# A change to a kernel

A Trainium2 kernel in Tile. Each change is traced through the code before it is run; then its result is given, and at the end why.

## The inputs

From the reference program:

~~~python
D_MODEL = 1024
BATCH = 1
SEQ = 512
DEPTH = 1
PLE_DIM = 256
DN_HEADS = 4
DN_HEAD_DIM = 128
DN_WIDTH = DN_HEADS * DN_HEAD_DIM
CONV_WIDTH = 4
CHUNK = 64
DA_HEADS = 4
DA_HEAD_DIM = 64
DA_V_DIM = 2 * DA_HEAD_DIM
DA_QK_WIDTH = DA_HEADS * 2 * DA_HEAD_DIM
DA_WIDTH = DA_HEADS * DA_V_DIM
Q_BLOCK = 128
N_GROUPS = 4
EXPERTS_PER_GROUP = 4
N_EXPERTS = N_GROUPS * EXPERTS_PER_GROUP
TOP_K_IN_GROUP = 2
EXPERT_FF = 256
IN_SIZES = (3 * DN_WIDTH, DN_WIDTH, DN_HEADS, DN_HEADS, DA_QK_WIDTH, DA_QK_WIDTH, DA_WIDTH, 2 * D_MODEL)
IN_DIM = sum(IN_SIZES)
LN_EPS = 1e-5
RMS_EPS = 1e-6
kernel_name = 'hybrid_deltanet_diffattn_hmoe_deepnorm'
_first_inputs = setup_inputs
_narrow_inputs = setup_inputs
~~~

The reference program's inputs, by name, type and shape:

~~~text
x: float32 [1, 512, 1024]
p: float32 [1, 1, 512, 256]
emb_ln_g: float32 [1024]
emb_ln_b: float32 [1024]
w_in: float32 [1, 1024, 5640]
b_in: float32 [1, 5640]
conv_w: float32 [1, 4, 1536]
dn_a_log: float32 [1, 4]
dn_dt_bias: float32 [1, 4]
dn_norm_w: float32 [1, 128]
w_dn_o: float32 [1, 512, 1024]
da_lq1: float32 [1, 64]
da_lk1: float32 [1, 64]
da_lq2: float32 [1, 64]
da_lk2: float32 [1, 64]
da_subln_w: float32 [1, 128]
w_da_o: float32 [1, 512, 1024]
w_out: float32 [1, 1024, 1024]
ln1_g: float32 [1, 1024]
ln1_b: float32 [1, 1024]
w_router_group: float32 [1, 1024, 4]
b_router_group: float32 [1, 4]
w_router_expert: float32 [1, 1024, 16]
b_router_expert: float32 [1, 16]
w_exp_gate: float32 [1, 16, 1024, 256]
w_exp_up: float32 [1, 16, 1024, 256]
w_exp_down: float32 [1, 16, 256, 1024]
w_ple_gate: float32 [1, 1024, 1024]
b_ple_gate: float32 [1, 1024]
w_ple_proj: float32 [1, 256, 1024]
ln2_g: float32 [1, 1024]
ln2_b: float32 [1, 1024]
~~~

## The kernel

This version passes the check below. Parts that the changes do not touch are left out, as marked.

~~~python
import math
from contextlib import ExitStack, contextmanager
import concourse.bass as bass
import concourse.tile as tile
from concourse import mybir
from concourse._compat import with_exitstack
F32 = mybir.dt.float32
F32R = mybir.dt.float32r
BF16 = mybir.dt.bfloat16
I32 = mybir.dt.int32
AF = mybir.ActivationFunctionType
OP = mybir.AluOpType
AX = mybir.AxisListType
PSUM = bass.MemoryType.PSUM
DRAM = bass.MemoryType.DRAM
S = 512
D = 1024
NT = 4
NE = 16
ALPHA = 2.0 ** 0.25
LN_EPS = 1e-5
RMS_EPS = 1e-6
LAM_INIT = 0.8 - 0.6 * math.exp(-0.3 * 0)
BIG = 1e30
PGW = (262, 262, 262, 258)
PW = 504
C_EMBG, C_EMBB, C_BIN, C_CONV, C_DNW, C_SUB = 0, 8, 16, 56, 104, 105
NCOL = 106
R_ALOG, R_DT, R_LQ, R_LK = 0, 4, 8, 136
R_BB, R_BPG = 264, 784
R_EG, R_EB, R_G1, R_B1, R_G2, R_B2 = 1828, 2852, 3876, 4900, 5924, 6948
NROW = 7972
K_ID, K_U, K_ONE, K_CAP, K_M1, K_M2, K_IOTA, K_PID = 0, 128, 256, 384, 512, 576, 640, 768
K_DESC = 773
K_DIST = 780
NCST = 780 + 512
NKEEP = 780
NB, NM, NM2, NX, NY = 19, 13, 7, 3, 2
LOADS, SPLITS, PGL, AHEAD, PRE, LSLOPE, LMIN = 7, 2, 8, 3, 4, 0.5, 3
def steps(gen):
    for _ in gen:
        pass
def weave(main, side, per):
    n = 0
    live = True
    for _ in main:
        n += 1
        if live and n % per == 0:
            live = next(side, None) is not None
    for _ in side:
        pass
@with_exitstack
def block_kernel(ctx, tc, x, pT, wA, wB, wO, wM, wPG, wPP, wE, wD, cols, rows, consts, out):
    nc = tc.nc
    PE, DVE, ACT, POOL = nc.tensor, nc.vector, nc.scalar, nc.gpsimd
    cp = ctx.enter_context(tc.tile_pool(name="cp", bufs=1))
    bp = ctx.enter_context(tc.tile_pool(name="bp", bufs=NB))
    sp = ctx.enter_context(tc.tile_pool(name="sp", bufs=3))
    mps = ExitStack()
    mp = mps.enter_context(tc.tile_pool(name="mp", bufs=NM))
    pg = ctx.enter_context(tc.tile_pool(name="pg", bufs=3, space=PSUM))
    pt = ctx.enter_context(tc.tile_pool(name="pt", bufs=5, space=PSUM))
    dp = ctx.enter_context(tc.tile_pool(name="dp", bufs=1, space=DRAM))
    n_tiles = [0]
    mids = [mp]
    def nm(base):
        n_tiles[0] += 1
        return f"{base}_{n_tiles[0]}"
    def big(shape, dt=F32, name="big"):
        return bp.tile([128] + list(shape), dt, name=nm(name), tag="B")
    def mid(shape, dt=F32, name="mid"):
        return mids[-1].tile([128] + list(shape), dt, name=nm(name), tag="M")
    def small(w, dt=F32, name="small"):
        return cp.tile([128, w], dt, name=nm(name))
    def tiny(w, name, dt=F32):
        return sp.tile([128, w], dt, name=name, tag="tiny4")
    def bank(name="ps"):
        return pt.tile([128, 512], F32, name=nm(name), tag="T")
    def gbank(name="pg"):
        return pg.tile([128, 512], F32, name=nm(name), tag="G")
    def h4(ap):
        return ap.rearrange("p (h d) -> p h d", h=4)
    def bc(ap2, n):
        return ap2.rearrange("p (h o) -> p h o", o=1).to_broadcast([128, 4, n])
    def row_ap(off, n):
        return bass.AP(tensor=rows.tensor, offset=rows.offset + off, ap=[[0, 128], [1, n]])
    @contextmanager
    def strict(*engines):
        traced = nc.cur_bb.bb.instructions
        n0 = len(traced)
        yield
        for eng in engines:
            mine = [i for i in traced[n0:] if i.engine == eng.engine]
            for a_, b_ in zip(mine, mine[1:]):
                tc.add_manual_dep(b_, a_.name, mybir.DependencyInfo(mybir.DependencyClass.NoSync, mybir.DependencyReason.DATA),
                                  reason="program order")
    def behind(eng):
        return tc.issue_after(next(i for i in reversed(nc.cur_bb.bb.instructions) if i.engine == eng.engine))
    cst = cp.tile([128, NKEEP], F32, name="cst")
    emb = big([2, 1024], name="emb")
    xt = [big([2, 1024], name="x") for _ in range(2)]
    ptile = big([2, 512], name="ptile")
    def load_x(t):
        nc.sync.dma_start(xt[t // 2][:, t % 2, :], x[t * 128:(t + 1) * 128, :])
    load_x(0)
    nc.sync.dma_start(cst[:, 0:K_CAP], consts[:, 0:K_CAP])
    nc.sync.dma_start(ptile, pT)
    col = cp.tile([128, NCOL], F32, name="col")
    ident = cst[:, K_ID:K_ID + 128]
    upper = cst[:, K_U:K_U + 128]
    ones = cst[:, K_ONE:K_ONE + 128]
    cap = cst[:, K_CAP:K_CAP + 128]
    iota = cst[:, K_IOTA:K_IOTA + 128]
    pid = cst[:, K_PID:K_PID + 4]
    dummy = cst[:, K_PID + 4:K_PID + 5]
    desc = cst[:, K_DESC:K_DESC + 4]
    half = cp.tile([128, 32], F32, name="half")
    POOL.memset(half[:, :16], -0.5)
    POOL.memset(half[:, 16:], 0.5)
    junk = cp.tile([128, 128], F32, name="junk")
    def pool_pow(out_ap, in_ap, n, neg=True):
        e = half[:, 0:n] if neg else half[:, 16:16 + n]
        POOL.tensor_tensor(out_ap, in_ap, e, op=OP.pow)
    stream = [("PP", 0, wPP, [2, 1024])]
    for c in range(2):
        stream.append(("B", c, wB[c], [8, 260]))
    for c in range(12):
        stream.append(("A", c, wA[c], [8, 256]))
    for a in range(2):
        for j in range(2):
            stream.append(("A", 12 + 4 * a + 2 * j, wA[12 + 4 * a + 2 * j], [8, 256]))
            stream.append(("A", 13 + 4 * a + 2 * j, wA[13 + 4 * a + 2 * j], [8, 256]))
            stream.append(("O", (a, j), wO[a, j], [4, 512]))
    for c in range(4):
        stream.append(("M", c, wM[c], [4, 512]))
    for c in range(3):
        stream.append(("PG", c, wPG[c], [8, 262]))
    for e in range(NE):
        stream.append(("E", (e, 0), wE[e, 0], [4, 512]))
        stream.append(("E", (e, 1), wE[e, 1], [4, 512]))
        if e:
            stream.append(("D", e - 1, wD[e - 1], [2, 1024]))
        if e == 4 - PRE:
            stream.append(("PG", 3, wPG[3], [8, 262]))
    stream.append(("D", NE - 1, wD[NE - 1], [2, 1024]))
    where = {(k, i): n for n, (k, i, _, _) in enumerate(stream)}
    raw, parts = {}, {}
    nload, nsplit = [0], [0]
    def flat(ap, nd):
        return ap if nd == 2 else ap.rearrange("p a b -> p (a b)")
    def load_to(n):
        while nload[0] < min(n, len(stream)):
            i = nload[0]
            k, _, src, shp = stream[i]
            raw[i] = big(shp, name="w" + k)
            nc.sync.dma_start(flat(raw[i], 3), flat(src, 3))
            nload[0] += 1
    def split_to(n):
        while nsplit[0] < min(n, 2 * len(stream)):
            i, j = divmod(nsplit[0], 2)
            k, _, _, shp = stream[i]
            load_to(i + 1)
            n2, w = shp[0] // 2, shp[1]
            r = raw[i][:, j * n2:(j + 1) * n2, :]
            hl = big([2, n2, w], F32R, name="s" + k)
            ACT.activation(hl[:, 0], r, AF.Copy)
            DVE.tensor_tensor(hl[:, 1], r, hl[:, 0].bitcast(F32), op=OP.subtract)
            parts[i, j] = hl
            if j:
                raw.pop(i)
            nsplit[0] += 1
    def weights(kind, idx, loads=3, splits=2):
        n = where[kind, idx]
        n2 = stream[n][3][0] // 2
        load_to(n + 1 + loads)
        def get(k, sl=slice(None)):
            j, kk = divmod(k, n2)
            split_to(2 * n + j + 1 + splits)
            hl = parts[n, j]
            return hl[:, 0, kk, sl], hl[:, 1, kk, sl]
        return get
    def mm3(ps, n, term):
        for i in range(n):
            (lh, ll), (rh, rl) = term(i)
            PE.matmul(ps, lh, rh, start=i == 0, stop=False)
            PE.matmul(ps, lh, rl, start=False, stop=False)
            PE.matmul(ps, ll, rh, start=False, stop=i == n - 1)
            yield 1
    load_to(1)
    nc.sync.dma_start(emb.rearrange("p a b -> p (a b)"), row_ap(R_EG, 2048))
    load_x(1)
    load_x(2)
    load_x(3)
    load_to(3)
    nc.sync.dma_start(col, cols)
    nc.sync.dma_start(cst[:, K_CAP:], consts[:, K_CAP:NKEEP])
    rw = small(R_LQ, name="rw")
    nc.sync.dma_start(rw, row_ap(0, R_LQ))
    bb = [mid([260], name="bb") for _ in range(2)]
    for i in range(2):
        nc.sync.dma_start(bb[i], row_ap(R_BB + 260 * i, 260))
    ppd = dp.tile([S, D], F32, name="ppd")
    pth = big([2, 512], F32R, name="pth")
    ptl = big([2, 512], F32R, name="ptl")
    def split_p():
        ACT.activation(pth, ptile, AF.Copy)
        DVE.tensor_tensor(ptl, ptile, pth.bitcast(F32), op=OP.subtract)
    def ple_proj():
        w = weights("PP", 0, loads=2, splits=0)
        po = [big([2, 1024], name="PPo") for _ in range(2)]
        for t in range(NT):
            tq = slice(t * 128, (t + 1) * 128)
            for nh in range(2):
                ps = gbank()
                sl = slice(nh * 512, (nh + 1) * 512)
                yield from mm3(ps, 2, lambda k: ((pth[:, k, tq], ptl[:, k, tq]), w(k, sl)))
                ACT.activation(po[t // 2][:, t % 2, sl], ps, AF.Copy, scale=0.5 / ALPHA)
            nc.sync.dma_start(ppd[tq, :], po[t // 2][:, t % 2, :])
    hTh = [big([4, 512], F32R, name="hTh") for _ in range(2)]
    hTl = [big([4, 512], F32R, name="hTl") for _ in range(2)]
    h0d = dp.tile([S, D], F32, name="h0d")
    def row_stats(src, r, eps):
        st = sp.tile([128, 2, 6], F32, name="bnst")
        mv = sp.tile([128, 2], F32, name="bnmv", tag="tiny4")
        for i in range(2):
            DVE.bn_stats(st[:, i, :], src[:, i * 512:(i + 1) * 512])
        DVE.bn_aggr(mv, st)
        ve = tiny(1, "bnve")
        DVE.tensor_scalar(ve, mv[:, 1:2], eps, None, op0=OP.add)
        pool_pow(r, ve, 1)
        return mv[:, 0:1]
    rstd0 = small(4, name="rstd0")
    def affine(ht, mu, r, gb):
        DVE.scalar_tensor_tensor(ht, ht, mu, gb[:, 0, :], op0=OP.subtract, op1=OP.mult)
        DVE.scalar_tensor_tensor(ht, ht, r, gb[:, 1, :], op0=OP.mult, op1=OP.add)
    def norm_rows(ht, r, gb, eps=LN_EPS):
        affine(ht, row_stats(ht, r, eps), r, gb)
    def turn_rows(ht, hh, hl, tq):
        for kk in range(2):
            ps = bank("psh")
            for k in range(4):
                PE.transpose(ps[:, k * 128:(k + 1) * 128], ht[:, (kk * 4 + k) * 128:(kk * 4 + k + 1) * 128], ident)
            ACT.activation(hh[kk][:, :, tq], h4(ps), AF.Copy)
            DVE.tensor_tensor(hl[kk][:, :, tq], h4(ps), hh[kk][:, :, tq].bitcast(F32), op=OP.subtract)
    def x_rows(t):
        return xt[t // 2][:, t % 2, :]
    def stats0(t):
        return row_stats(x_rows(t), rstd0[:, t:t + 1], LN_EPS)
    def keep0(t):
        nc.sync.dma_start(h0d[t * 128:(t + 1) * 128, :], x_rows(t))
    def turn0(t):
        turn_rows(x_rows(t), hTh, hTl, slice(t * 128, (t + 1) * 128))
    nmu0 = small(4, name="nmu0")
    ss0 = small(4, name="ss0")
    def sums0(t):
# ... lines 256 to 264 left out
        DVE.tensor_tensor(nmu, nmu, rs, op=OP.mult)
        ACT.activation(x_rows(t), x_rows(t), AF.Identity, bias=nmu, scale=rs)
        POOL.tensor_tensor(x_rows(t), x_rows(t), emb[:, 0, :], op=OP.mult)
        yield 1
    def shifted0(t):
        DVE.tensor_tensor(x_rows(t), x_rows(t), emb[:, 1, :], op=OP.add)
    def hk(k):
        return hTh[k // 4][:, k % 4, :], hTl[k // 4][:, k % 4, :]
    def cut(pair, tq):
        return pair[0][:, tq], pair[1][:, tq]
    ple = ple_proj()
    def ple_steps(n):
        for _ in range(n):
            next(ple, None)
# ... lines 279 to 316 left out
    VB = big([4, 520], name="VB")
    def vda(c, t):
        w = weights("B", c)
        ps = gbank()
        tq = slice(t * 128, (t + 1) * 128)
        steps(mm3(ps[:, :260], 8, lambda k: (cut(hk(k), tq), w(k))))
        DVE.tensor_tensor(VB[:, t, c * 260:(c + 1) * 260], ps[:, :260], bb[c], op=OP.add)
    with strict(PE, DVE, ACT):
        vda(0, 0)
# ... lines 326 to 333 left out
    def proj(c, use):
        w = weights("A", c)
        for i in range(2):
            ps = gbank()
            yield from mm3(ps, 8, lambda k: (w(k, slice(i * 128, (i + 1) * 128)), hk(k)))
            use(2 * c + i, ps)
    def bcol(b):
        return col[:, C_BIN + b:C_BIN + b + 1]
    def conv_to(dst, b0):
        def use(b, ps):
            pad = mid([515], name="pad")
            POOL.memset(pad[:, 0:3], 0.0)
            w = [col[:, C_CONV + 4 * b + j:C_CONV + 4 * b + j + 1] for j in range(4)]
            ACT.activation(pad[:, 3:515], ps, AF.Identity, bias=bcol(b))
            acc = mid([512], name="acc")
            ACT.activation(acc, ps, AF.Identity, bias=bw3[:, b:b + 1], scale=w[3])
            for j in range(3):
                DVE.scalar_tensor_tensor(acc, pad[:, j:j + 512], w[j], acc, op0=OP.mult, op1=OP.add)
            th = mid([512], name="th")
            ACT.activation(th, acc, AF.Tanh, scale=0.5)
            DVE.scalar_tensor_tensor(dst[:, b - b0, :], th, 1.0, acc, op0=OP.add, op1=OP.mult)
        return use
    def projs(c0, use):
        yield from proj(c0, use)
        yield from proj(c0 + 1, use)
    KT = big([4, 512], name="KT")
    steps(projs(0, conv_to(KT, 0)))
    b2 = cp.tile([128, 4, 4], F32, name="b2")
    ACT.activation(b2, VB[:, :, 256:260], AF.Tanh, scale=0.5)
    DVE.tensor_scalar(b2, b2, 1.0, 0.5, op0=OP.add, op1=OP.mult)
    ax = cp.tile([128, 4, 4], F32, name="ax")
    DVE.tensor_tensor(ax, VB[:, :, 516:520],
                      rw[:, R_DT:R_DT + 4].rearrange("p (o h) -> p o h", o=1).to_broadcast([128, 4, 4]), op=OP.add)
    aa = cp.tile([128, 4, 4], F32, name="aa")
    DVE.scalar_tensor_tensor(aa, ax, -1.0, ax, op0=OP.mult, op1=OP.max)
    ACT.activation(aa, aa, AF.Exp, scale=-1.0)
    DVE.tensor_scalar(aa, aa, 1.0, None, op0=OP.add)
    ACT.activation(aa, aa, AF.Ln)
    gg = cp.tile([128, 4, 4], F32, name="gg")
    DVE.scalar_tensor_tensor(gg, ax, 0.0, aa, op0=OP.max, op1=OP.add)
# ... lines 374 to 379 left out
    PT = big([4, 4, 128], name="PT")
    AT = big([4, 4, 128], name="AT")
    X = big([4, 4, 128], name="X")
    T = big([4, 4, 128], name="T")
    KG = big([3, 4, 128], name="KG")
    PX = big([2, 32, 32], name="PX")
    PB, XB = PX[:64, 0], PX[:64, 1]
    PBd = dp.tile([4, 4, 4, 32, 32], F32, name="PBd")
    XBd = dp.tile([4, 4, 4, 32, 32], F32, name="XBd")
    def hcol(a, c, h):
        return a[:, c * 4 + h:c * 4 + h + 1]
    def prep_k():
# ... lines 392 to 413 left out
        DVE.tensor_tensor(ww, rc, b2f, op=OP.mult)
        DVE.tensor_scalar(nw, ww, -1.0, None, op0=OP.mult)
        DVE.tensor_scalar(se, se, 0.25, None, op0=OP.mult)
        pool_pow(sv, se, 16, neg=False)
        yield 1
        for c in range(4):
# ... lines 420 to 424 left out
            E = AT[:, c]
# ... lines 426 to 433 left out
            P_ = PT[:, c]
# ... lines 435 to 440 left out
        nc.sync.dma_start(PB, PBd.rearrange("c b h j i -> (c b h) j i"))
        POOL.memset(XB, 0.0)
        POOL.memset(XB.rearrange("p a b -> p (a b)")[:, 0:1024:33], 1.0)
        POOL.memset(X, 0.0)
        TB = mid([256], name="TB")[:64]
        for i in range(31, 0, -1):
# ... lines 447 to 459 left out
    QT = big([4, 512], name="QT")
    VT = big([4, 512], name="VT")
    def qv():
        yield from projs(2, conv_to(QT, 4))
        yield from projs(4, conv_to(VT, 8))
    weave(qv(), prep_k(), 1)
    ZG = big([4, 512], name="ZG")
    OR = big([4, 4, 128], name="OR")
    def zgate(b, ps):
        zb = mid([512], name="zb")
        ACT.activation(zb, ps, AF.Identity, bias=bcol(b))
        th = mid([512], name="zth")
        ACT.activation(th, zb, AF.Tanh, scale=0.5)
        DVE.scalar_tensor_tensor(ZG[:, b - 12, :], th, 1.0, zb, op0=OP.add, op1=OP.mult)
    KA = big([4, 512], name="KA")
    QA = big([4, 512], name="QA")
    def to_qa(b, ps):
        ACT.activation(QA[:, b - 16, :], ps, AF.Identity, bias=nbq[:, b - 16:b - 15], scale=-0.125)
    def to_ka(b, ps):
        ACT.activation(KA[:, b - 20, :], ps, AF.Identity, bias=bcol(b))
    def zqk():
        yield from proj(7, zgate)
        yield from projs(8, to_qa)
        yield from projs(10, to_ka)
    def inverse():
# ... lines 485 to 501 left out
        def ev(a):
            return a.rearrange("p h (n t s) -> p h n t s", n=2, t=2)[:, :, :, 0, :]
        def od(a):
            return a.rearrange("p h (n t s) -> p h n t s", n=2, t=2)[:, :, :, 1, :]
        def q4(a):
            return a.rearrange("p (h n s) -> p h n s", h=4, n=2)
        mk = cst[:, K_M1:K_M1 + 64].rearrange("p (o n s) -> p o n s", o=1, n=2).to_broadcast([128, 4, 2, 32])
        Zs = []
        for c in range(4):
# ... lines 511 to 513 left out
            Z = mid([4, 128], name="Z")
            POOL.memset(Z, 0.0)
            DVE.tensor_tensor(ev(Z), q4(pz[:, 0:256]), mk, op=OP.mult)
            Zs.append(Z)
            yield 1
        for c in range(4):
# ... lines 520 to 528 left out
        for c in range(4):
# ... lines 530 to 532 left out
            Z = mid([4, 64], name="Z2")
            ACT.activation(Z[64:128].rearrange("p h s -> p (h s)"), pz[64:128, 0:256], AF.Copy)
            Zs.append(Z)
            yield 1
        for c in range(4):
# ... lines 538 to 542 left out
    def scan():
        ST = None
        for c in range(4):
# ... lines 546 to 548 left out
            for h in range(4):
                PE.transpose(psv[:, h * 128:(h + 1) * 128], VT[:, h, tk], ident)
            vs = mid([4, 128], name="vs")
            for h in range(4):
                ACT.activation(vs[:, h, :], psv[:, h * 128:(h + 1) * 128], AF.Copy, scale=hcol(sv, c, h))
# ... lines 554 to 563 left out
            for h in range(4):
                PE.matmul(py[:, h * 128:(h + 1) * 128], X[:, c, h, :], vs[:, h, :], start=True, stop=True)
            vt = mid([4, 128], name="vt")
            DVE.tensor_tensor(vt, h4(py), bc(ww[:, c4], 128), op=OP.mult)
            yield 1
            if c < 3:
# ... lines 570 to 572 left out
                SN = mid([4, 128], name="ST")
# ... lines 574 to 579 left out
            if c:
                pqs = bank("pqs")
                for h in range(4):
                    PE.matmul(pqs[:, h * 128:(h + 1) * 128], QT[:, h, tk], ST[:, h, :], start=True, stop=True)
                os_ = mid([4, 128], name="os")
                for h in range(4):
                    ACT.activation(os_[:, h, :], pqs[:, h * 128:(h + 1) * 128], AF.Copy, scale=hcol(eg, c, h))
# ... lines 587 to 594 left out
            if c < 3:
                ST = SN
# ... lines 597 to 603 left out
    OHL = {}
    def split_o(c, po, norm, gate):
        tk = slice(c * 128, (c + 1) * 128)
        oh, ol = OHL[norm]
        f = mid([4, 128], name="of")
        if gate is not None:
            DVE.scalar_tensor_tensor(f, h4(po), dnw[:, 0:1], gate[:, :, tk], op0=OP.mult, op1=OP.mult)
            ACT.activation(oh[:, :, tk], f, AF.Copy)
        else:
            DVE.tensor_scalar(f, h4(po), dnw[:, 1:2], None, op0=OP.mult)
            ACT.activation(oh[:, :, tk], h4(po), AF.Copy, scale=dnw[:, 1:2])
        DVE.tensor_tensor(ol[:, :, tk], f, oh[:, :, tk].bitcast(F32), op=OP.subtract)
    def dn_out():
        OHL[0] = (big([4, 512], F32R, name="OH"), big([4, 512], F32R, name="OL"))
        for c in range(4):
            po = bank("po")
            for h in range(4):
                PE.transpose(po[:, h * 128:(h + 1) * 128], OR[:, c, h, :], ident)
            split_o(c, po, 0, ZG)
            yield 1
    def delta():
        yield from inverse()
        yield from scan()
        yield from dn_out()
    steps(proj(6, zgate))
    weave(zqk(), delta(), 1)
    ltm = mid([2, 64], name="ltm")
    lqk = mid([256], name="lqk")
    nc.sync.dma_start(lqk, row_ap(R_LQ, 256))
    lsum = small(4, name="lsum")
    DVE.tensor_tensor(ltm.rearrange("p a b -> p (a b)"), lqk[:, 0:128], lqk[:, 128:256], op=OP.mult)
    DVE.tensor_reduce(lsum[:, 0:2], ltm, axis=AX.X, op=OP.add)
    ACT.activation(lsum[:, 0:2], lsum[:, 0:2], AF.Exp)
    DVE.tensor_tensor(lsum[:, 2:3], lsum[:, 1:2], lsum[:, 0:1], op=OP.subtract)
    DVE.tensor_scalar(lsum[:, 3:4], lsum[:, 2:3], -LAM_INIT, None, op0=OP.add)
    nlam = lsum[:, 3:4]
    AB = big([4, 512], name="AB")
# ... lines 641 to 643 left out
    def attention():
        OHL[1] = (big([4, 512], F32R, name="AH"), big([4, 512], F32R, name="AL"))
        st = {}
        def score(i):
# ... lines 648 to 650 left out
            if h == 0:
                st["s0", qt] = sp.tile([128, 4], F32, name="s0", tag="s0")
# ... lines 653 to 655 left out
            for m in range(2):
                ps = bank("psc")
                PE.matmul(ps[:, :kl], QA[m * 64:(m + 1) * 64, h, tq], KA[m * 64:(m + 1) * 64, h, :kl], start=True, stop=True)
                tt = mid([512], name="tt")
                DVE.tensor_tensor_reduce(tt[:, :kl], ps[:, :kl], AB[:, h, 512 - kl:], scale=1.0, scalar=3.0e38, op0=OP.add,
                                         op1=OP.min, accum_out=mn[:, m:m + 1])
                ACT.activation(tt[:, :kl], tt[:, :kl], AF.Exp, bias=mn[:, m:m + 1], scale=-1.0,
                               accum_out=(s0[:, h:h + 1] if m == 0 else s1))
                P01.append(tt)
            DVE.reciprocal(cc, s1)
            DVE.tensor_scalar(cc, cc, s0[:, h:h + 1], nlam, op0=OP.mult, op1=OP.mult)
            DVE.scalar_tensor_tensor(P01[0][:, :kl], P01[1][:, :kl], cc, P01[0][:, :kl], op0=OP.mult, op1=OP.add)
            st["a", i] = P01[0]
        def turn(i):
            qt, h = divmod(i, 4)
            a = st.pop(("a", i))
            ps = bank("pat")
            for k in range(qt + 1):
                PE.transpose(ps[:, k * 128:(k + 1) * 128], a[:, k * 128:(k + 1) * 128], ident)
            aT = mid([512], name="aT")
            ACT.activation(aT[:, :(qt + 1) * 128], ps[:, :(qt + 1) * 128], AF.Copy)
            st["aT", i] = aT
        def value(i):
# ... lines 679 to 686 left out
            if h == 3:
# ... lines 688 to 694 left out
                pool_pow(r4, e4, 4)
                on = mid([4, 128], name="on")
                DVE.tensor_tensor(on, h4(po), bc(r4, 128), op=OP.mult)
                st["on", qt] = on
        def finish(qt):
            on = st.pop(("on", qt))
            ps = bank("pot")
            for h in range(4):
                PE.transpose(ps[:, h * 128:(h + 1) * 128], on[:, h, :], ident)
            split_o(qt, ps, 1, None)
# ... lines 705 to 718 left out
    MHL = {}
    def mixing(a):
        for j in range(2):
            ths = []
            def gate(b, ps):
                th = mid([512], name="gth")
                ACT.activation(th, ps, AF.Tanh, bias=hb[:, b - 24:b - 23], scale=0.5)
                ths.append(th)
            for jj in range(2):
                yield from proj(12 + 4 * a + 2 * j + jj, gate)
# ... lines 729 to 751 left out
    mids.append(ctx.enter_context(tc.tile_pool(name="mq", bufs=NM2)))
    hp = ctx.enter_context(tc.tile_pool(name="hp", bufs=2))
    MH, ML = MHL[0], MHL[1]
    ln1 = big([2, 1024], name="ln1")
    nc.sync.dma_start(ln1.rearrange("p a b -> p (a b)"), row_ap(R_G1, 2048))
    h1d = dp.tile([S, D], F32, name="h1d")
# ... lines 758 to 762 left out
    LG = cp.tile([128, 4, 20], F32, name="LG")
    acc = dp.tile([S + 128, D], F32, name="acc")
    def two(hi, lo, k):
        return hi[k // 4][:, k % 4, :], lo[k // 4][:, k % 4, :]
    def wout(nh, t):
        tq = slice(t * 128, (t + 1) * 128)
        ps = gbank()
        w = [weights("M", 2 * nh + i, loads=4, splits=3) for i in range(2)]
        steps(mm3(ps, 8, lambda k: (cut(two(MH, ML, k), tq), w[k // 4](k % 4))))
        s1 = h1[t // 2][:, t % 2, nh * 512:(nh + 1) * 512]
        DVE.scalar_tensor_tensor(s1, ps, 0.5 / ALPHA, s1, op0=OP.mult, op1=OP.add)
    def ln1_rows(t):
        tq = slice(t * 128, (t + 1) * 128)
        ht = h1[t // 2][:, t % 2, :]
        norm_rows(ht, rstd1[:, t:t + 1], ln1, LN_EPS / ALPHA ** 2)
        nc.sync.dma_start(h1d[tq, :], ht)
        nc.sync.dma_start(acc[tq, PW:], ht[:, PW:])
    def ln1_turn(t):
        turn_rows(h1[t // 2][:, t % 2, :], H1H, H1L, slice(t * 128, (t + 1) * 128))
    def gate_p(c, t):
        n = PGW[c]
        c0 = sum(PGW[:c])
        w = weights("PG", c, loads=PGL)
        tq = slice(t * 128, (t + 1) * 128)
        ps = gbank()
        steps(mm3(ps[:, :n], 8, lambda k: (cut(two(H1H, H1L, k), tq), w(k, slice(0, n)))))
        o = 20 if c == 0 else 0
        if c == 0:
            DVE.tensor_tensor(LG[:, t, :], ps[:, :20], bpg[:, 0:20], op=OP.add)
        return ps, n, o, c0
    def gate_p_use(c, t, ps, n, o, c0):
        xb = mid([262], name="xb")
        d0 = c0 + o - 20
        e0 = d0 - PW * (c // 2)
        pp = PP[c // 2][:, t, e0:e0 + n - o]
        DVE.tensor_tensor(xb[:, :n - o], ps[:, o:n], bpg[:, c0 + o:c0 + n], op=OP.add)
        ACT.activation(xb[:, :n - o], xb[:, :n - o], AF.Tanh, scale=0.5)
        DVE.scalar_tensor_tensor(pp, xb[:, :n - o], 1.0, pp, op0=OP.add, op1=OP.mult)
        if c < 2:
            DVE.tensor_tensor(pp, h1[t // 2][:, t % 2, d0:d0 + n - o], pp, op=OP.add)
        if c == 1:
            nc.sync.dma_start(acc[t * 128:(t + 1) * 128, 0:PW], PP[0][:, t, :])
    for t in range(NT):
        wout(0, t)
    PP = [big([4, PW], name="PP"), big([4, D - PW], name="PP")]
# ... lines 808 to 814 left out
    RT = {}
    def route():
        def t3(n, name, dt=F32):
            return cp.tile([128, 4, n], dt, name=nm(name))
        def t1(name):
            return cp.tile([128, 4], F32, name=nm(name))
        def b3(a, n):
            return a.rearrange("p (t o) -> p t o", o=1).to_broadcast([128, 4, n])
        descb = desc.rearrange("p (o e) -> p o e", o=1).to_broadcast([128, 4, 4])
        def first_max(src, name):
            m = t1(name + "m")
            DVE.tensor_reduce(m, src, axis=AX.X, op=OP.max)
            q = t3(4, name + "q")
            DVE.tensor_tensor(q, src, b3(m, 4), op=OP.is_equal)
            DVE.tensor_tensor(q, q, descb, op=OP.mult)
            f = t1(name + "f")
            DVE.tensor_reduce(f, q, axis=AX.X, op=OP.max)
            DVE.tensor_tensor(q, q, b3(f, 4), op=OP.is_equal)
            return m, q
        rl = LG[:, :, 0:4]
        m, og = first_max(rl, "rg")
        ex = t3(4, "ex")
        DVE.tensor_tensor(ex, rl, b3(m, 4), op=OP.subtract)
        ACT.activation(ex, ex, AF.Exp)
        gs = t1("gs")
        DVE.tensor_reduce(gs, ex, axis=AX.X, op=OP.add)
        DVE.tensor_scalar(gs, gs, 2.0 * ALPHA, None, op0=OP.mult)
        gv = t1("gv")
        DVE.reciprocal(gv, gs)
        pr = cp.tile([128, 4, 4, 4], F32, name="rpr")
        l4 = t3(4, "l4")
        for t in range(4):
            DVE.tensor_tensor(pr[:, t], LG[:, t, 4:20].rearrange("p (g e) -> p g e", g=4),
                              og[:, t, :].rearrange("p (g o) -> p g o", o=1).to_broadcast([128, 4, 4]), op=OP.mult)
            DVE.tensor_reduce(l4[:, t, :], pr[:, t].rearrange("p g e -> p e g"), axis=AX.X, op=OP.add)
        m1, o1 = first_max(l4, "r1")
        DVE.scalar_tensor_tensor(l4, o1, -BIG, l4, op0=OP.mult, op1=OP.add)
        m2, o2 = first_max(l4, "r2")
        x2 = t1("x2")
        DVE.tensor_tensor(x2, m2, m1, op=OP.subtract)
        ACT.activation(x2, x2, AF.Exp)
        den = t1("den")
        DVE.tensor_scalar(den, x2, 1.0, None, op0=OP.add)
        DVE.reciprocal(den, den)
        W12 = cp.tile([128, 8], F32, name="W12")
        DVE.tensor_tensor(W12[:, 0:4], gv, den, op=OP.mult)
        DVE.tensor_tensor(W12[:, 4:8], W12[:, 0:4], x2, op=OP.mult)
        R = cp.tile([128, 8, 48], F32, name="Rr")
        mx = cp.tile([128, 4, 16], BF16, name="mx")
        for c, o_ in enumerate((o1, o2)):
            for t in range(4):
                DVE.tensor_tensor(R[:, c * 4 + t, 32:48].rearrange("p (g e) -> p g e", g=4),
                                  og[:, t, :].rearrange("p (g o) -> p g o", o=1).to_broadcast([128, 4, 4]),
                                  o_[:, t, :].rearrange("p (o e) -> p o e", o=1).to_broadcast([128, 4, 4]), op=OP.mult)
        DVE.tensor_tensor(mx, R[:, 0:4, 32:48], R[:, 4:8, 32:48], op=OP.add)
        ob = cp.tile([128, 128], BF16, name="ob")
        DVE.tensor_copy(ob, ones)
        ub = cp.tile([128, 128], BF16, name="ub")
        DVE.tensor_tensor(ub, upper, ident, op=OP.subtract)
        yield 1
        pp = bank("ppos")
        PE.matmul(pp[:, 0:64], ub, mx.rearrange("p a b -> p (a b)"), start=True, stop=False)
        for t in range(3):
            PE.matmul(pp[:, (t + 1) * 16:64], ob, mx[:, t:t + 1, :].to_broadcast([128, 3 - t, 16]), start=False, stop=t == 2)
        pc = bank("pcnt")
        for t in range(4):
            PE.matmul(pc[:, 0:16], ob, mx[:, t, :], start=t == 0, stop=t == 3)
        for c in range(2):
            DVE.tensor_tensor(R[:, c * 4:c * 4 + 4, 0:16], R[:, c * 4:c * 4 + 4, 32:48],
                              pp[:, 0:64].rearrange("p (t e) -> p t e", t=4), op=OP.mult)
        pos = cp.tile([128, 8], F32, name="pos")
        DVE.tensor_reduce(pos, R[:, :, 0:16], axis=AX.X, op=OP.add)
        for c in range(2):
            DVE.tensor_tensor(R[:, c * 4:c * 4 + 4, 0:16], R[:, c * 4:c * 4 + 4, 32:48], b3(pid, 16), op=OP.mult)
        DVE.tensor_tensor(R[:, :, 16:32], R[:, :, 32:48],
                          W12.rearrange("p (t o) -> p t o", o=1).to_broadcast([128, 8, 16]), op=OP.mult)
        cn = cp.tile([128, 17], F32, name="cn")
        DVE.tensor_copy(cn[:, 0:16], pc[:, 0:16])
        DVE.tensor_reduce(cn[:, 16:17], cn[:, 0:16], axis=AX.X, op=OP.max)
        ci = cp.tile([128, 17], I32, name="ci")
        DVE.tensor_copy(ci, cn)
        RT["n"], RT["R"], RT["pos"] = ci, R, pos
        yield 1
        RT["g"], RT["s"], RT["w"] = slots(0)
    def slots(b):
        pos = RT["pos"]
        if b:
            pos = sp.tile([128, 8], F32, name="posb", bufs=1)
            DVE.tensor_scalar(pos, RT["pos"], -128.0 * b, None, op0=OP.add)
        pi = bank("pidx")
        for c in range(8):
            oh = mid([128], name="oh")
            DVE.tensor_scalar(oh, iota, pos[:, c:c + 1], None, op0=OP.is_equal)
            PE.matmul(pi[:, 0:48], oh, RT["R"][:, c, :], start=c == 0, stop=c == 7)
        tg = cp.tile([128, 16], I32, name=nm("tg"))
        DVE.tensor_copy(tg, pi[:, 0:16])
        tw = cp.tile([128, 16], F32, name=nm("tw"))
        DVE.tensor_copy(tw, pi[:, 16:32])
        tf = cp.tile([128, 16], F32, name=nm("tf"))
        DVE.tensor_scalar(tf, pi[:, 32:48], ndum, dummy, op0=OP.mult, op1=OP.add)
        DVE.tensor_tensor(tf, tf, pi[:, 0:16], op=OP.add)
        ts_ = cp.tile([128, 16], I32, name=nm("ts"))
        DVE.tensor_copy(ts_, tf)
        if not b:
            RT["row"] = tf
        return tg, ts_, tw
    def half_slot(name):
        return hp.tile([128, 1024], F32, name=nm(name), tag=name, bufs=NX if name == "xr" else NY)
    def gather(idxg):
        xr = half_slot("xr")
        POOL.indirect_dma_start(out=xr, out_offset=None, in_=h1d, in_offset=bass.IndirectOffsetOnAxis(ap=idxg, axis=0))
        return xr
    def turn_x(xr, split):
        xT = big([2, 8, 128], F32R if split else F32, name="xT")
        for kk in range(2):
            ps = bank("psx")
            for k in range(4):
                PE.transpose(ps[:, k * 128:(k + 1) * 128], xr[:, (kk * 4 + k) * 128:(kk * 4 + k + 1) * 128], ident)
            ks = slice(kk * 4, kk * 4 + 4)
            ACT.activation(xT[:, 0, ks, :], h4(ps), AF.Copy)
            if split:
                DVE.tensor_tensor(xT[:, 1, ks, :], h4(ps), xT[:, 0, ks, :].bitcast(F32), op=OP.subtract)
        return xT
    def up(xT, gu, mmul):
        ps = gbank("pup")
        steps(mmul(ps, 8, lambda k: ((xT[:, 0, k, :], xT[:, 1, k, :]), gu(k))))
        th = mid([512], name="eth")
        ACT.activation(th[:, :256], ps[:, :256], AF.Tanh, scale=0.5)
        DVE.scalar_tensor_tensor(th[:, :256], th[:, :256], 1.0, ps[:, :256], op0=OP.add, op1=OP.mult)
        DVE.tensor_tensor(th[:, 256:], th[:, :256], ps[:, 256:], op=OP.mult)
        return th
    def turn_h(th, split):
        ps = bank("psf")
        for f in range(2):
            PE.transpose(ps[:, f * 128:(f + 1) * 128], th[:, 256 + f * 128:256 + (f + 1) * 128], ident)
        hT = mid([2, 2, 128], F32R if split else F32, name="hT")
        p3 = ps[:, :256].rearrange("p (k d) -> p k d", k=2)
        ACT.activation(hT[:, 0], p3, AF.Copy)
        if split:
            DVE.tensor_tensor(hT[:, 1], p3, hT[:, 0].bitcast(F32), op=OP.subtract)
        return hT
    def down(hT, dw, wcol, idxs, mmul, keep=None):
        y = half_slot("y") if keep is None else None
        for nh in range(2):
            ps = gbank("pdn")
            sl = slice(nh * 512, (nh + 1) * 512)
            steps(mmul(ps, 2, lambda f: ((hT[:, 0, f, :], hT[:, 1, f, :]), dw(f, sl))))
            if keep is not None:
                ACT.activation(keep[:, 0, sl], ps, AF.Copy, scale=wcol)
                DVE.scalar_tensor_tensor(keep[:, 1, sl], ps, wcol, keep[:, 0, sl].bitcast(F32), op0=OP.mult, op1=OP.subtract)
                continue
            ACT.activation(y[:, sl], ps, AF.Copy, scale=wcol)
        if keep is not None:
            return
        POOL.indirect_dma_start(out=acc, out_offset=bass.IndirectOffsetOnAxis(ap=idxs, axis=0), in_=y, in_offset=None,
                                compute_op=OP.add)
    def ecol(n, e):
        return RT[n][:, e:e + 1]
    for t in range(3):
        gate_p_use(0, t, *gate_p(0, t))
    ln1_turn(3)
    q = gate_p(1, 0)
    p3 = gate_p(0, 3)
    rt = route()
    next(rt)
    gate_p_use(1, 0, *q)
    q = [gate_p(1, 1), gate_p(1, 2)]
    gate_p_use(0, 3, *p3)
    for t in (1, 2):
        gate_p_use(1, t, *q[t - 1])
    units = [(1, 3)] + [(c, t) for c in (2, 3) for t in range(NT)]
    def unit():
        if units:
            c, t = units.pop(0)
            gate_p_use(c, t, *gate_p(c, t))
    unit()
    next(rt)
    q = gate_p(*units[0])
    steps(rt)
    rows_of = {e: gather(ecol("g", e)) for e in range(AHEAD)}
    gate_p_use(*units.pop(0), *q)
    for _ in range(PRE - 1):
        unit()
    zero = mid([512], name="zero")
    POOL.memset(zero, 0.0)
    for i in range(2):
        nc.sync.dma_start(acc[S:S + 128, i * 512:(i + 1) * 512], zero)
    xTs = {0: turn_x(rows_of.pop(0), True)}
    hTs = {}
    def ahead(e):
        return max(LOADS - int(e * LSLOPE), LMIN)
    def finish_expert(e):
        down(hTs.pop(e), weights("D", e, loads=ahead(e), splits=SPLITS), ecol("w", e), ecol("s", e), mm3)
    for e in range(NE):
        if e + AHEAD < NE:
            rows_of[e + AHEAD] = gather(ecol("g", e + AHEAD))
        gus = [weights("E", (e, i), loads=ahead(e), splits=SPLITS) for i in range(2)]
        th = up(xTs.pop(e), lambda k: gus[k // 4](k % 4), mm3)
        if e + 1 < NE:
            xTs[e + 1] = turn_x(rows_of.pop(e + 1), True)
        if e:
            finish_expert(e - 1)
        hTs[e] = turn_h(th, True)
        unit()
    ln2 = big([2, 1024], name="ln2")
    nc.sync.dma_start(ln2.rearrange("p a b -> p (a b)"), row_ap(R_G2, 2048))
    to_row = big([4, 128], F32R, name="to_row")
    for t in range(NT):
        DVE.tensor_scalar(to_row[:, t, :], iota, 128.0 * t, RT["row"][:, NE - 1:NE], op0=OP.add, op1=OP.is_equal)
    ylast = big([2, 1024], F32R, name="ylast")
    down(hTs.pop(NE - 1), weights("D", NE - 1), ecol("w", NE - 1), None, mm3, keep=ylast)
    def mm1(ps, n, term):
        for i in range(n):
            (l, _), (r, _) = term(i)
            PE.matmul(ps, l, r, start=i == 0, stop=i == n - 1)
            yield 1
    top = nc.values_load(RT["n"][:1, 16:17], min_val=0, max_val=S)
    with tc.If(top > 128):
        gd = dp.tile([3, 128, 16], I32, name="ovg")
        sd = dp.tile([3, 128, 16], I32, name="ovs")
        wd = dp.tile([3, 128, 16], F32, name="ovw")
        for b in range(1, 4):
            tg, ts_, tw = slots(b)
            nc.sync.dma_start(gd[b - 1], tg)
            nc.sync.dma_start(sd[b - 1], ts_)
            nc.sync.dma_start(wd[b - 1], tw)
        with tc.For_i(0, NE, 1) as e:
            cnt = nc.values_load(RT["n"][:1, bass.ds(e, 1)], min_val=0, max_val=S)
            for b in range(1, 4):
                with tc.If(cnt > 128 * b):
                    ig, is_, iw = tiny(1, "ig", I32), tiny(1, "is", I32), tiny(1, "iw")
                    nc.sync.dma_start(ig, gd[b - 1, :, bass.ds(e, 1)])
                    nc.sync.dma_start(is_, sd[b - 1, :, bass.ds(e, 1)])
                    nc.sync.dma_start(iw, wd[b - 1, :, bass.ds(e, 1)])
                    we = [big([4, 512], name="we") for _ in range(2)]
                    for kh in range(2):
                        nc.sync.dma_start(flat(we[kh], 3), wE[bass.ds(e, 1), kh].rearrange("o p a b -> (o p) (a b)"))
                    wd_ = big([2, 1024], name="wd")
                    nc.sync.dma_start(flat(wd_, 3), wD[bass.ds(e, 1)].rearrange("o p a b -> (o p) (a b)"))
                    xT = turn_x(gather(ig), False)
                    hT = turn_h(up(xT, lambda k: (we[k // 4][:, k % 4, :], None), mm1), False)
                    down(hT, lambda f, sl: (wd_[:, f, sl], None), iw, is_, mm1)
    at = [big([2, 1024], name="at") for _ in range(2)]
    for t in range(NT):
        r = at[t // 2][:, t % 2, :]
        nc.sync.dma_start(r, acc[t * 128:(t + 1) * 128, :])
        POOL.tensor_tensor(r[:, PW:], r[:, PW:], PP[1][:, t, :], op=OP.add)
    CUT = 640
    for t in range(NT):
        r = at[t // 2][:, t % 2, :]
        rs = sp.tile([128, 2], F32, name="rs")
        for nh in range(2):
            ps = bank("plast")
            sl = slice(nh * 512, (nh + 1) * 512)
            for i in range(2):
                PE.matmul(ps, to_row[:, t, :], ylast[:, i, sl], start=i == 0, stop=i == 1)
            DVE.tensor_tensor_reduce(r[:, sl], ps, r[:, sl], scale=1.0, scalar=0.0, op0=OP.add, op1=OP.add,
                                     accum_out=rs[:, nh:nh + 1])
        nmu, ss, sd, nb = (sp.tile([128, 1], F32, name=n) for n in ("nmu", "ss", "sd", "nb"))
        DVE.tensor_scalar(nmu, rs[:, 0:1], rs[:, 1:2], -1.0 / D, op0=OP.add, op1=OP.mult)
        z = big([1024], name="z")
        ACT.activation(z, r, AF.Square, bias=nmu, accum_out=ss)
        DVE.tensor_scalar(ss, ss, 1.0 / D, LN_EPS / ALPHA ** 2, op0=OP.mult, op1=OP.add)
        pool_pow(sd, ss, 1)
        DVE.tensor_tensor(nb, nmu, sd, op=OP.mult)
        ACT.activation(z, r, AF.Identity, bias=nb, scale=sd)
        for eng, sl in ((DVE, slice(0, CUT)), (POOL, slice(CUT, D))):
            eng.tensor_tensor(z[:, sl], z[:, sl], ln2[:, 0, sl], op=OP.mult)
            eng.tensor_tensor(z[:, sl], z[:, sl], ln2[:, 1, sl], op=OP.add)
        nc.sync.dma_start(out[t * 128:(t + 1) * 128, :], z)
def lay_out(i):
    import numpy as np
    a = {k: np.asarray(v) for k, v in i.items()}
    f = np.float32
    w = a["w_in"][0]
    def kblk(m):
        n = m.shape[1]
        return m.reshape(-1, 128, n).transpose(1, 0, 2)
    starts = [512, 768, 0, 256, 1024, 1280, 1536, 1792, 2056, 2312, 2568, 2824]
    starts += [3592 + 256 * j for j in range(8)]
    wA = np.stack([kblk(w[:, s:s + 256]) for s in starts])
    wB = np.stack([kblk(np.concatenate([w[:, 3080:3336], w[:, 2048:2052]], 1)),
                   kblk(np.concatenate([w[:, 3336:3592], w[:, 2052:2056]], 1))])
    od, oa = a["w_dn_o"][0], a["w_da_o"][0]
    wO = np.stack([np.stack([kblk(m[:, j * 512:(j + 1) * 512]) for j in range(2)]) for m in (od, oa)])
    wo = a["w_out"][0]
    wM = np.stack([kblk(wo[kh * 512:(kh + 1) * 512, nh * 512:(nh + 1) * 512]) for nh in range(2) for kh in range(2)])
    pgm = np.concatenate([a["w_router_group"][0], a["w_router_expert"][0], a["w_ple_gate"][0]], 1)
    wPG = np.zeros((4, 128, 8, 262), f)
    c = 0
    for j, n in enumerate(PGW):
        wPG[j, :, :, :n] = kblk(pgm[:, c:c + n])
        c += n
    wPP = kblk(a["w_ple_proj"][0])
    gu = np.concatenate([a["w_exp_gate"][0], a["w_exp_up"][0]], 2)
    wE = gu.reshape(16, 2, 4, 128, 512).transpose(0, 1, 3, 2, 4)
    wD = a["w_exp_down"][0].reshape(16, 2, 128, 1024).transpose(0, 2, 1, 3)
    bi = a["b_in"][0]
    cols = np.zeros((128, NCOL), f)
    cols[:, C_EMBG:C_EMBG + 8] = a["emb_ln_g"].reshape(8, 128).T
    cols[:, C_EMBB:C_EMBB + 8] = a["emb_ln_b"].reshape(8, 128).T
    bstart = [s + 128 * j for s in starts for j in range(2)]
    cstart = bstart[:12]
    for n, s in enumerate(bstart):
        cols[:, C_BIN + n] = bi[s:s + 128]
    for n, s in enumerate(cstart):
        cols[:, C_CONV + 4 * n:C_CONV + 4 * n + 4] = a["conv_w"][0][:, s:s + 128].T
    cols[:, C_DNW] = a["dn_norm_w"][0]
    cols[:, C_SUB] = a["da_subln_w"][0]
    rows = np.concatenate([
# ... lines 1125 to 1133 left out
    cst[:, K_ONE:K_ONE + 128] = 1.0
    cst[:, K_CAP:K_CAP + 128] = np.where(p <= j, 0.0, -BIG)
    j32 = np.array([0, 64]).repeat(32) + np.tile(np.arange(32), 2)
    cst[:, K_M1:K_M1 + 64] = (p // 32) == (j32[None, :] // 32 + 1)
# ... lines 1138 to 1142 left out
    dist = 384 + p - np.arange(512)[None, :]
    cst[:, K_DIST:K_DIST + 512] = np.where(dist >= 0, dist, BIG)
    arrays = {
        "x": a["x"].reshape(S, D), "pT": a["p"].reshape(S, 256).T.reshape(2, 128, S).transpose(1, 0, 2),
        "wA": wA, "wB": wB, "wO": wO, "wM": wM, "wPG": wPG, "wPP": wPP, "wE": wE, "wD": wD,
        "cols": cols, "rows": rows, "consts": cst}
    return {k: np.ascontiguousarray(v) for k, v in arrays.items()}
_ARGS = ["x", "pT", "wA", "wB", "wO", "wM", "wPG", "wPP", "wE", "wD", "cols", "rows", "consts"]
def kernel(**inputs):
    import concourse.bacc as _bacc
    import concourse.tile as _tile
    from concourse.bass_utils import run_bass_kernel_spmd as _run
    arrays = lay_out(inputs)
    nc = _bacc.Bacc("TRN2", target_bir_lowering=False, num_devices=1)
    args = [nc.dram_tensor(n, arrays[n].shape, mybir.dt.from_np(arrays[n].dtype), kind="ExternalInput").ap() for n in _ARGS]
    out = nc.dram_tensor("out", (S, D), F32, kind="ExternalOutput").ap()
    with _tile.TileContext(nc) as tc:
        block_kernel(tc, *args, out)
    r = _run(nc, [arrays], core_ids=[0])
    return r.results[0]["out"].reshape(1, S, D)
~~~

## The check

Each version is built for the chip and then run in the instruction-level simulator with its race detector on. The run must end, and the outputs must be finite and agree with the reference within bounds. A version can fail by a data race, a semaphore race, a deadlock, NaN or inf, wrong values, a read of memory that it has not written, or a refusal by the build. The simulator fills memory that was never written with NaN and refuses most reads of bytes that still belong to an earlier tile. Tile gives a tile its slot at its first write; tiles of one tag take their slots in the order in which the code first writes them, while other ready work may be reordered; a deadlock over slots is found when the kernel is built.

## Change 1, to the kernel above

~~~diff
--- before.py
+++ after.py
@@ -36,7 +36,8 @@
 NCST = 780 + 512
 NKEEP = 780
 NB, NM, NM2, NX, NY = 19, 13, 7, 3, 2
-LOADS, SPLITS, PGL, AHEAD, PRE, LSLOPE, LMIN = 7, 2, 8, 3, 4, 0.5, 3
+DEEP, FIRST = 2, 0
+LOADS, SPLITS, PGL, AHEAD, PRE, LSLOPE, LMIN = 6, 2, 8, 3, 4, 0.25, 3
 def steps(gen):
     for _ in gen:
         pass
@@ -136,9 +137,11 @@
     for c in range(3):
         stream.append(("PG", c, wPG[c], [8, 262]))
     for e in range(NE):
+        if e == NE - 1:
+            stream.append(("D", e - 1, wD[e - 1], [2, 1024]))
         stream.append(("E", (e, 0), wE[e, 0], [4, 512]))
         stream.append(("E", (e, 1), wE[e, 1], [4, 512]))
-        if e:
+        if 0 < e < NE - 1:
             stream.append(("D", e - 1, wD[e - 1], [2, 1024]))
         if e == 4 - PRE:
             stream.append(("PG", 3, wPG[3], [8, 262]))
@@ -146,6 +149,7 @@
     where = {(k, i): n for n, (k, i, _, _) in enumerate(stream)}
     raw, parts = {}, {}
     nload, nsplit = [0], [0]
+    loads = []
     def flat(ap, nd):
         return ap if nd == 2 else ap.rearrange("p a b -> p (a b)")
     def load_to(n):
@@ -154,6 +158,10 @@
             k, _, src, shp = stream[i]
             raw[i] = big(shp, name="w" + k)
             nc.sync.dma_start(flat(raw[i], 3), flat(src, 3))
+            loads.append(nc.cur_bb.bb.instructions[-1])
+            if i >= where["E", (FIRST, 0)]:
+                tc.add_manual_dep(loads[i], loads[i - DEEP].name,
+                                  mybir.DependencyInfo(mybir.DependencyClass.Sync, mybir.DependencyReason.DATA), reason="few loads in flight")
             nload[0] += 1
     def split_to(n):
         while nsplit[0] < min(n, 2 * len(stream)):
@@ -903,7 +911,7 @@
             DVE.tensor_scalar(pos, RT["pos"], -128.0 * b, None, op0=OP.add)
         pi = bank("pidx")
         for c in range(8):
-            oh = mid([128], name="oh")
+            oh = sp.tile([128, 128], F32, name="oh", tag="oh")
             DVE.tensor_scalar(oh, iota, pos[:, c:c + 1], None, op0=OP.is_equal)
             PE.matmul(pi[:, 0:48], oh, RT["R"][:, c, :], start=c == 0, stop=c == 7)
         tg = cp.tile([128, 16], I32, name=nm("tg"))
@@ -922,7 +930,7 @@
         return hp.tile([128, 1024], F32, name=nm(name), tag=name, bufs=NX if name == "xr" else NY)
     def gather(idxg):
         xr = half_slot("xr")
-        POOL.indirect_dma_start(out=xr, out_offset=None, in_=h1d, in_offset=bass.IndirectOffsetOnAxis(ap=idxg, axis=0))
+        POOL.indirect_dma_start(out=xr, out_offset=None, in_=h1d, in_offset=bass.IndirectOffsetOnAxis(ap=idxg, axis=0), bounds_check=S - 1, oob_is_err=False)
         return xr
     def turn_x(xr, split):
         xT = big([2, 8, 128], F32R if split else F32, name="xT")
@@ -991,7 +999,7 @@
     next(rt)
     q = gate_p(*units[0])
     steps(rt)
-    rows_of = {e: gather(ecol("g", e)) for e in range(AHEAD)}
+    rows_of = {e: gather(ecol("s", e)) for e in range(AHEAD)}
     gate_p_use(*units.pop(0), *q)
     for _ in range(PRE - 1):
         unit()
@@ -1007,12 +1015,14 @@
         down(hTs.pop(e), weights("D", e, loads=ahead(e), splits=SPLITS), ecol("w", e), ecol("s", e), mm3)
     for e in range(NE):
         if e + AHEAD < NE:
-            rows_of[e + AHEAD] = gather(ecol("g", e + AHEAD))
+            rows_of[e + AHEAD] = gather(ecol("s", e + AHEAD))
+        if e == NE - 1:
+            finish_expert(e - 1)
         gus = [weights("E", (e, i), loads=ahead(e), splits=SPLITS) for i in range(2)]
         th = up(xTs.pop(e), lambda k: gus[k // 4](k % 4), mm3)
         if e + 1 < NE:
             xTs[e + 1] = turn_x(rows_of.pop(e + 1), True)
-        if e:
+        if 0 < e < NE - 1:
             finish_expert(e - 1)
         hTs[e] = turn_h(th, True)
         unit()
@@ -1051,7 +1061,7 @@
                         nc.sync.dma_start(flat(we[kh], 3), wE[bass.ds(e, 1), kh].rearrange("o p a b -> (o p) (a b)"))
                     wd_ = big([2, 1024], name="wd")
                     nc.sync.dma_start(flat(wd_, 3), wD[bass.ds(e, 1)].rearrange("o p a b -> (o p) (a b)"))
-                    xT = turn_x(gather(ig), False)
+                    xT = turn_x(gather(is_), False)
                     hT = turn_h(up(xT, lambda k: (we[k // 4][:, k % 4, :], None), mm1), False)
                     down(hT, lambda f, sl: (wd_[:, f, sl], None), iw, is_, mm1)
     at = [big([2, 1024], name="at") for _ in range(2)]
~~~

### Trace

1. Hunks in the diff's order.
 - Constants: adds `DEEP, FIRST = 2, 0`; `LOADS` goes from 7 to 6 and `LSLOPE` from 0.5 to 0.25.
 - Stream: moves `("D", 14)` ahead of `("E", (15, 0))`.
 - `loads` list and a Sync edge: each weight load from `("E", (0, 0))` on depends on the load two places earlier (tag "B" buffers).
 - `slots`: `oh` moves from tag "M" to an `sp` tag "oh", three buffers of 512 bytes per partition.
 - `gather`: adds `bounds_check=S - 1, oob_is_err=False` (tag "xr", three buffers).
 - The gather index changes from `"g"` to `"s"` in three places, the overflow branch included.
 - Expert loop: `finish_expert(14)` moves ahead of `up` at e = 15.

2. Constants. `ahead(e)` was 7, 7, 6, 6, 5, 5, 4, 4, 3 for e = 0..8, then 3. It is now 6 for e = 0..3, 5 for 4..7, 4 for 8..11 and 3 for 12..15. It grows by one at e = 6..11 only. Could 19 "B" slots run out there? By then the four remaining `unit()` calls, at e = 0..3, have consumed the last gate chunks, so `H1H`, `H1L` and `h1` have no printed use left. Live at e = 6: `PP[1]`, two `xT`, about six raw loads, about four E halves and at most two D halves, about 15. The early experts, where other tiles are still live, look no further ahead than before. No slot shortage shows.

3. Stream against consumption. The tail is now E14,0; E14,1; D13; D14; E15,0; E15,1; D15. At e = 14 `up` uses E14, then `finish_expert(13)` uses D13. At e = 15 `finish_expert(14)` uses D14, then `up` uses E15, and D15 follows the loop. The orders agree. Does `finish_expert(14)` have its operand? `hTs[e] = turn_h(th, True)` stored `hTs[14]` at the end of trip 14, and `xTs[15]` was made in that trip too. The conditions `e == NE - 1` and `0 < e < NE - 1` finish experts 0..14 once each.

4. The load edge. `loads.append(...)` runs for every stream entry, so `loads[i]` is entry i and `loads[i - 2]` exists at the threshold. The edge goes from a later DMA to an earlier one, as does slot reuse in stream order. Two loads may be in flight, and no edge points forward, so it closes no cycle. The class is Sync, a wait on completion; the Trainium skill's DMA page says a completion wait is the ordering that counts, and this edge only adds one.

5. `oh` in `sp`. Each trip c of 8 writes `oh` whole by `DVE.tensor_scalar`, and `PE.matmul(pi[:, 0:48], oh, ...)` reads it. Trip 3 reuses trip 0's buffer after that matmul, which depends on nothing later. Growth is 1,536 bytes per partition, and the total cannot be formed from the printed lines. The operand dtype is still F32.

6. What does index `"s"` hold? `RT["g"], RT["s"], RT["w"] = slots(0)`, so `"s"` is `ts_`. It is cast from `tf = pi[:, 32:48] * ndum + dummy + pi[:, 0:16]`. For an occupied slot the one-hot sum gives 1 in `pi[:, 32:48]` and the token in `pi[:, 0:16]`, so with `ndum` cancelling `dummy` the index is the token. For an empty slot both sums are 0 and the index is `dummy`. The lines setting `ndum` and the value of `dummy` are left out. The printed use fixes the role: `acc` has `S + 128` rows, `acc[S:S + 128]` is zeroed as a scrap area, and `"s"` is the scatter index whose empty slots must miss rows 0..511. Hence empty slots point at rows 512..639.

7. Is the out-of-range index handled? `h1d` has 512 rows and the bound is 511. With `oob_is_err=False` an index such as 612 raises no error, and that row transfers nothing. So the access to `h1d` stays in bounds. Under the old `"g"` an empty slot had index 0 and fetched row 0, so all 128 partitions of `xr` were written.

8. How many rows are skipped? 512 tokens with two experts each give 1,024 assignments over 16 x 128 = 2,048 first-block slots. At least half the slots are empty, 64 of 128 per expert on average. Positions fill from 0 upward, so the missing partitions are the top ones. For an expert with 64 tokens, partitions 64..127 of `xr` receive no bytes.

9. Who else writes those partitions? `half_slot("xr")` only allocates. No memset of `xr` is printed; the sole writer is the `indirect_dma_start`. The first three gathers, e = 0..2 with `AHEAD = 3`, take the three "xr" buffers for the first time, so no earlier gather can have filled the rows. Later gathers reuse them, and a high row above every earlier count in that slot still lacks a write.

10. Who reads them? `turn_x` runs `PE.transpose(ps[:, k * 128:(k + 1) * 128], xr[:, ...], ident)` over all 128 partitions. The first is `xTs = {0: turn_x(rows_of.pop(0), True)}`. For expert 0 it reads the unfetched partitions, full rows of 1,024 floats, in every k. Nothing narrows the read to the occupied count.

11. What lies in those bytes? `hp` is entered late, after "mq", and where its memory comes from depends on left-out lines (`mps` is an ExitStack whose close is not printed). If it is fresh memory, the bytes are the simulator's NaN. If it overlaps the earlier "mp" pool, they still hold an earlier "M" tile's data, and the check refuses most reads of an earlier tile's bytes. For the second and later users of a buffer, the remainder can still hold an earlier `xr` tile's data.

12. Could the zero weight make this harmless? `ecol("w", e)` is 0 for an empty slot and its result goes to a scrap row, so finite leftovers would not reach `out`. But 0 x NaN is NaN, and the last expert's `to_row` matmul contracts over all 128 slots of `ylast`, so a NaN row would spread into every output row. Finite leftovers avoid that, yet reading them is itself what the check refuses.

13. Overflow branch. `turn_x(gather(is_), False)` has the same partial write when its branch is taken. `ig` is still loaded but unused, which harms nothing.

14. Weighing. Load edge, stream order, loop order and `oh` all close on printed lines. The gather does not: its skipped partitions have no writer before `PE.transpose` reads them, whatever the schedule, and at least half the slots are empty. The forecast is a read of unwritten or foreign bytes at expert 0's transpose. NaN is second, if such a read is let through on fresh memory. A pass remains possible if the skipped rows count as written and the leftovers happen to be finite.

Verdict before the run: it reads memory that it has not written, or goes out of bounds (chance of passing: 22 in 100).

### Result

The version produced NaN or inf.

~~~text
NonfiniteError: psx_599_4293 has 136 nan elements, 0.20751953125%
~~~

## Trying a fix

Steps 8 to 10 found this fault. `psx_599_4293` is a `turn_x` bank. Its 136 NaN are 0.20751953125% of 65,536, so most skipped bytes likely held finite leftovers. Every `xr` needs a full write before its gather, and clearing inside `gather` covers the overflow branch too.

~~~diff
--- before.py
+++ after.py
@@ -931,4 +931,5 @@
     def gather(idxg):
         xr = half_slot("xr")
+        POOL.memset(xr, 0.0)
         POOL.indirect_dma_start(out=xr, out_offset=None, in_=h1d, in_offset=bass.IndirectOffsetOnAxis(ap=idxg, axis=0), bounds_check=S - 1, oob_is_err=False)
         return xr
~~~

The memset writes all 128 partitions, and the gather then overwrites only the occupied ones, so empty slots give zeros with weight 0. The memset becomes the tile's first write and waits for the transposes three gathers back, which precede it in code. No space is added. The remaining risk is a fault in the load edge or in the bound's handling that the NaN hid, and it looks modest. Chance of passing: 85 in 100.

The patched version passed the check.

The run confirms that clearing the skipped rows cures the fault; the patched version was not run on a chip. "Every `xr` needs a full write before its gather" asks too much: by the code, one clear of each of the `NX` = 3 buffers would leave finite rows of weight 0 later. Each gather now also waits for its own memset. That most skipped elements of this bank were not NaN follows from the count, since one skipped row alone gives 512 elements of the bank; which tiles left them there rests on left-out lines. The overflow branch, the load edge and the new orders were not tested alone.

## Why change 1 failed

The deciding rule, NaN in memory that was never written, belongs to the check. Before the change the index `"g"` was 0 for an empty slot, so row 0 filled its partition of `xr`.

On a chip (not run) finite leftovers are harmless so long as they do not overflow on the way to the zero weight; NaN bits in expert 15's rows would reach `out` through `to_row`, since 0 x NaN is NaN. Which bytes lie there is unsettled.

The trace in hindsight. Steps 7 to 10 hold and decide the case: skipped rows, no other writer, a full-height transpose. Step 14 put a refused or unwritten read first and "NaN is second"; the message reports NaN.

Step 12's "reading them is itself what the check refuses" goes too far: the failing run reported no refusal, and its 136 NaN are fewer than the 512 elements that one skipped row gives the bank.

Step 11 offered all NaN or a refusal; the few NaN point to a mixture. Its view of where `hp` lies rested on left-out lines, and step 6 inferred `dummy` from its use.

The patched version keeps the load edge, the stream order and the `oh` tag, and none of them made the check fail.

To carry over. When a gather's index list is replaced by one whose out-of-range entries are silently skipped, check who first writes the skipped rows of every rotating buffer and whether a later read, or a product with a zero weight, still covers them.
